# A change to a kernel

A Trainium2 kernel in raw Bass for eight cores. Each change is traced through the code before it is run; then its result is given, and at the end why.

## The inputs

From the reference program:

~~~python
D_MODEL = 2048
BATCH = 2
SEQ = 4096
DEPTH = 1
ROPE_THETA = 500000.0
EPS = 1e-6
A_GROUPS = 8
A_GROUP_DIM = 128
A_WIDTH = A_GROUPS * A_GROUP_DIM
CHUNK = 128
B_HEADS = 8
B_KV_HEADS = 2
B_HEAD_DIM = 128
B_WIDTH = B_HEADS * B_HEAD_DIM
IDX_HEADS = 16
IDX_DIM = 64
TOPK_MAX = 256
Q_BLOCK = 128
M_HEADS = 4
M_HEAD_DIM = 256
M_WIDTH = M_HEADS * M_HEAD_DIM
MEM_LEN = 256
SPLIT_SIZES = (
    A_WIDTH, A_WIDTH, A_WIDTH,
    B_WIDTH, B_KV_HEADS * B_HEAD_DIM, B_KV_HEADS * B_HEAD_DIM,
    B_WIDTH,
    IDX_HEADS * IDX_DIM, IDX_DIM, IDX_HEADS,
    M_WIDTH, M_WIDTH,
    D_MODEL, D_MODEL, D_MODEL,
)
D_IN = sum(SPLIT_SIZES)
SPLIT_OFFSETS = tuple(int(o) for o in np.cumsum(SPLIT_SIZES)[:-1])
def setup_inputs(seed: int = 0) -> dict:
    key = jax.random.key(seed)
    ks = jax.random.split(key, 24)
    f32 = jnp.float32
    nrm = lambda k, shape, scale: jax.random.normal(k, shape, f32) * scale
    L = DEPTH
    return {
        'x': jax.random.normal(ks[0], (BATCH, SEQ, D_MODEL), f32),
        'mem': jax.random.normal(ks[1], (BATCH, MEM_LEN, D_MODEL), f32),
        'positions': jnp.arange(SEQ, dtype=jnp.int32)[None, :]
                     + jax.random.randint(ks[2], (BATCH, 1), 0, 1024, dtype=jnp.int32),
        'norm_gain': 1.0 + nrm(ks[3], (L, D_MODEL), 0.01),
        'w_in': nrm(ks[4], (L, D_MODEL, D_IN), D_MODEL ** -0.5),
        'gmlp_ln_gain': 1.0 + nrm(ks[5], (L, A_WIDTH), 0.01),
        'gmlp_ln_bias': nrm(ks[6], (L, A_WIDTH), 0.01),
        'spatial_w': nrm(ks[7], (L, A_GROUPS, CHUNK, CHUNK), CHUNK ** -0.5),
        'spatial_b': 1.0 + nrm(ks[8], (L, A_GROUPS, CHUNK), 0.1),
        'w_branch_a': nrm(ks[9], (L, A_WIDTH, D_MODEL), A_WIDTH ** -0.5),
        'q_norm_gain': 1.0 + nrm(ks[10], (L, B_HEAD_DIM), 0.01),
        'k_norm_gain': 1.0 + nrm(ks[11], (L, B_HEAD_DIM), 0.01),
        'idx_k_ln_gain': 1.0 + nrm(ks[12], (L, IDX_DIM), 0.01),
        'idx_k_ln_bias': nrm(ks[13], (L, IDX_DIM), 0.01),
        'w_branch_b': nrm(ks[14], (L, B_WIDTH, D_MODEL), B_WIDTH ** -0.5),
        'mem_norm_gain': 1.0 + nrm(ks[15], (L, D_MODEL), 0.01),
        'w_mem_kv': nrm(ks[16], (L, D_MODEL, 2 * M_WIDTH), D_MODEL ** -0.5),
        'mem_q_norm_gain': 1.0 + nrm(ks[17], (L, M_HEAD_DIM), 0.01),
        'mem_k_norm_gain': 1.0 + nrm(ks[18], (L, M_HEAD_DIM), 0.01),
        'w_branch_m': nrm(ks[19], (L, M_WIDTH, D_MODEL), M_WIDTH ** -0.5),
        'w_out': nrm(ks[20], (L, D_MODEL, D_MODEL), D_MODEL ** -0.5),
    }
~~~

## The kernel

This version passes the check below. Parts that the changes do not touch are left out, as marked.

~~~python
import numpy as np
import concourse.bass as bass
import concourse.mybir as mybir
from concourse.bass_utils import run_bass_kernel_spmd
F32 = mybir.dt.float32
BF16 = mybir.dt.bfloat16
I32 = mybir.dt.int32
AF = mybir.ActivationFunctionType
ALU = mybir.AluOpType
AX = mybir.AxisListType
D = 2048
SEQ = 4096
NB = 8
NOWN = NB * 128
# ... lines 15 to 38 left out
    def mark(self, *event):
        self.n += self.step
        self.table[event] = self.n
        return self.sem
    def at(self, *event):
        return self.sem, self.table[event] if self.counted else self.table.get(event, 1)
# ... lines 45 to 54 left out
        before, self.tenant[bank] = self.tenant[bank], drained
# ... lines 56 to 59 left out
class Mem:
# ... lines 61 to 63 left out
    def tile(self, name, free, dtype):
# ... lines 65 to 73 left out
        elif len(free) == 3:
            ap = ap.rearrange("p (a b c) -> p a b c", a=free[0], b=free[1], c=free[2])
        return ap
class Prog:
# ... lines 78 to 84 left out
        self.DVE = self.counter("dve_done")
        self.POOL = self.counter("pool_done")
# ... lines 87 to 107 left out
    def declare(self):
        def di(name, shape, dt=F32):
            return self.nc.dram_tensor(name, list(shape), dt, kind="ExternalInput").ap()
# ... lines 111 to 130 left out
        self.iq_d = self.nc.dram_tensor("iq_rows", [NB, 128, 1024], BF16, kind="Internal").ap()
        self.q_d = self.nc.dram_tensor("q_rows", [NB, 128, 1024], BF16, kind="Internal").ap()
        self.y = self.nc.dram_tensor("y", [NOWN, D], F32, kind="ExternalOutput").ap()
    def plan(self):
        m = self.m = Mem(self.nc)
        self.psum = self.nc.alloc_psum_tensor("ps", [128, 8, 512], F32)
        self.ident = m.tile("ident", [128], BF16)
# ... lines 138 to 142 left out
        self.iwf = m.tile("iwf", [NB, 16], F32)
# ... lines 144 to 190 left out
        self.diag = [m.tile(f"diag{i}", [16, 128], BF16) for i in range(2)]
# ... lines 192 to 214 left out
        self.qb.append(m.tile("qb1", [8, 128], BF16))
        self.zr = [m.tile(f"zr{i}", [512], BF16) for i in range(2)]
        zr_top = m.top
        self.relu.append(m.tile("relu2", [2, 512], BF16))
# ... lines 219 to 227 left out
        self.wbuf_late.append(m.tile("wl1", [16, 512], BF16))
# ... lines 229 to 239 left out
        self.vln = m.tile("vln", [NB, 1024], BF16)
# ... lines 241 to 254 left out
        self.sg.append(m.tile("sg2", [512], F32))
# ... lines 256 to 263 left out
        self.wbuf_late.append(m.tile("wl2", [16, 512], BF16))
# ... lines 265 to 270 left out
        self.wbuf_late.append(m.tile("wl3", [16, 512], BF16))
# ... lines 272 to 284 left out
        b, before = self.banks.take(name, drained)
# ... lines 286 to 303 left out
    def dve_const(self, e):
        e.memset(self.ones, 1.0).then_inc(self.DVE.mark("const", 0), 1)
        e.wait_ge(*self.POOL.at("const", 1))
        e.tensor_copy(out=self.ident, in_=self.identf).then_inc(self.DVE.mark("const", "all"), 1)
# ... lines 308 to 341 left out
    def pe_tr(self, e, t):
        e.wait_ge(*self.DVE.at("k", "xs", t))
        for half in range(2):
# ... lines 345 to 348 left out
            for c in range(8):
                kc = half * 8 + c
                i = e.transpose(out=pb[:, c * 128:(c + 1) * 128], in_=self.xs_of(t)[:, kc * 128:(kc + 1) * 128], identity=self.ident)
# ... lines 352 to 371 left out
    def pe_ktr(self, e, g):
        b, before = self.banks.take(("k", "ktr", g), (self.DVE, "k", "kT", g))
# ... lines 374 to 377 left out
        for h in range(2):
            for tt in range(4):
                i = e.transpose(out=pb[:, h * 512 + tt * 128:h * 512 + (tt + 1) * 128], in_=self.kn[g % 2][:, tt, h * 128:(h + 1) * 128], identity=self.ident)
        i.then_inc(self.PE.mark("k", "ktr", g), 1)
        b, before = self.banks.take(("k", "itr", g), (self.ACT, "k", "ikT", g))
# ... lines 383 to 386 left out
        for tt in range(4):
            i = e.transpose(out=pb[:, tt * 128:(tt + 1) * 128], in_=self.ikd[:, tt, :], identity=self.ident)
# ... lines 389 to 405 left out
    def act_keys(self, e, t):
# ... lines 407 to 411 left out
        if self.own(t):
            e.activation(out=self.iwf[:, t // 4, :], in_=ps[:, 320:336], func=AF.Copy, scale=float(0.25 * 0.125)).then_inc(self.ACT.mark("iw", t // 4), 1)
# ... lines 414 to 453 left out
    def dve_trig(self, e):
# ... lines 455 to 459 left out
        e.tensor_tensor(out=ang, in0=self.posf.unsqueeze(2).to_broadcast([128, 32, 24]), in1=self.row(R_INV).unsqueeze(1).to_broadcast([128, 32, 24]), op=ALU.mult).then_inc(self.DVE.mark("k", "tg", 0), 1)
        e.wait_ge(*self.DVE.at("k", "tg", 0))
        for which in range(2):
# ... lines 463 to 466 left out
            e.tensor_scalar(out=ki, in0=ang, scalar1=1.0 / (2 * PI), scalar2=None, op0=ALU.mult).then_inc(self.DVE.mark("k", "tg", 2 + which), 1)
# ... lines 468 to 470 left out
            e.scalar_tensor_tensor(out=rr, in0=kf, scalar=-2 * PI, in1=ang, op0=ALU.mult, op1=ALU.add).then_inc(self.DVE.mark("k", "tg", 6 + which), 1)
            e.wait_ge(*self.DVE.at("k", "tg", 6 + which))
            e.tensor_scalar(out=rr, in0=rr, scalar1=-PI, scalar2=PI, op0=ALU.max, op1=ALU.min).then_inc(self.DVE.mark("k", "ang", which), 1)
    def dve_xs(self, e, t):
# ... lines 475 to 482 left out
        e.scalar_tensor_tensor(out=self.xs_of(t), in0=self.x[t % 4], scalar=sm[:, 2:3], in1=self.gain, op0=ALU.mult, op1=ALU.mult).then_inc(self.DVE.mark("k", "xs", t), 1)
# ... lines 484 to 499 left out
    def dve_keys(self, e, t):
# ... lines 501 to 509 left out
        for h in range(2):
            e.scalar_tensor_tensor(out=self.kn[g % 2][:, tt, h * 128:(h + 1) * 128], in0=ps[:, h * 128:(h + 1) * 128], scalar=ks[:, 6 + h:7 + h], in1=self.row(R_GK), op0=ALU.mult, op1=ALU.mult).then_inc(self.DVE.mark("k", "kn", t, h), 1)
        e.tensor_scalar(out=self.ikc[g % 2][:, tt, :], in0=ps[:, 256:320], scalar1=ks[:, 0:1], scalar2=ks[:, 5:6], op0=ALU.subtract, op1=ALU.mult).then_inc(self.DVE.mark("k", "ikn", t), 1)
# ... lines 513 to 532 left out
    def pool_rope(self, e, ev, x1, x2, cos, sin, tmp, before):
        a, b, c, d = tmp
        if before is not None:
            e.wait_ge(*self.POOL.at(*before))
        e.tensor_tensor(out=a, in0=x1, in1=cos, op=ALU.mult).then_inc(self.POOL.mark(*ev, "r", 0), 1)
        e.tensor_tensor(out=b, in0=x2, in1=sin, op=ALU.mult).then_inc(self.POOL.mark(*ev, "r", 1), 1)
        e.tensor_tensor(out=c, in0=x2, in1=cos, op=ALU.mult).then_inc(self.POOL.mark(*ev, "r", 2), 1)
        e.tensor_tensor(out=d, in0=x1, in1=sin, op=ALU.mult).then_inc(self.POOL.mark(*ev, "r", 3), 1)
        e.wait_ge(*self.POOL.at(*ev, "r", 3))
        e.tensor_tensor(out=x1, in0=a, in1=b, op=ALU.subtract).then_inc(self.POOL.mark(*ev, "r", 4), 1)
        e.tensor_tensor(out=x2, in0=c, in1=d, op=ALU.add).then_inc(self.POOL.mark(*ev), 1)
    def pool_kv(self, e):
        e.wait_ge(*self.ACT.at("k", "trig", 1))
        e.wait_ge(*self.CONST.at("all"))
        for g in range(8):
            ts = slice(4 * g, 4 * g + 4)
            ikc = self.ikc[g % 2]
            e.wait_ge(*self.DVE.at("k", "ikn", 4 * g + 3))
            e.tensor_tensor(out=ikc, in0=ikc, in1=self.row(R_GIK).unsqueeze(1).to_broadcast([128, 4, 64]), op=ALU.mult).then_inc(self.POOL.mark("k", "ikg", g), 1)
            e.wait_ge(*self.POOL.at("k", "ikg", g))
            e.tensor_tensor(out=ikc, in0=ikc, in1=self.row(R_BIK).unsqueeze(1).to_broadcast([128, 4, 64]), op=ALU.add).then_inc(self.POOL.mark("k", "ikb", g), 1)
            kn = self.kn[g % 2].rearrange("p t (h d) -> p t h d", h=2)
            cosk = self.cos24[:, ts, 0:16].unsqueeze(2).to_broadcast([128, 4, 2, 16])
            sink = self.sin24[:, ts, 0:16].unsqueeze(2).to_broadcast([128, 4, 2, 16])
            tk = [r.rearrange("p (t h d) -> p t h d", t=4, h=2) for r in self.rt]
            self.pool_rope(e, ("k", "rope", g), kn[:, :, :, 0:16], kn[:, :, :, 16:32], cosk, sink, tk, ("k", "irope", g - 1) if g >= 1 else None)
            ti = [r[:, 0:32].rearrange("p (t d) -> p t d", t=4) for r in self.rt]
            self.pool_rope(e, ("k", "irope", g), ikc[:, :, 0:8], ikc[:, :, 8:16], self.cos24[:, ts, 16:24], self.sin24[:, ts, 16:24], ti, ("k", "rope", g))
            e.wait_ge(*self.POOL.at("k", "irope", g))
            if g >= 1:
                e.wait_ge(*self.PE.at("k", "itr", g - 1))
            e.tensor_copy(out=self.ikd.rearrange("p t (y d) -> p t y d", y=2), in_=ikc.unsqueeze(2).to_broadcast([128, 4, 2, 64])).then_inc(self.POOL.mark("k", "ikd", g), 1)
            if g == 4:
                self.pool_w(e, 0, self.w_in, O_IQ, 512, None)
            if g == 5:
                self.pool_w(e, 1, self.w_in, O_IQ + 512, 512, None)
    def q_where(self, u):
        return u // 8, u % 8, slice((u % 8) * 128, (u % 8 + 1) * 128)
    def pe_q(self, e):
        for u in range(32):
            ch, i, qs = self.q_where(u)
            if i == 0:
                e.wait_ge(*self.W[ch % 2].at("w", ch))
            drained = (self.ACT, "q", "n", u) if u < 16 else (self.DVE, "q", "n", u, 3)
            self.pe_proj(e, ("q", "raw", u), drained, lambda k: self.hT[:, k, qs], lambda k: self.wbuf[ch % 2][:, k, :])
            if u == 2:
                self.pe_ktr(e, 7)
            if u >= 2:
# ... lines 581 to 587 stand in the diff
        if before:
            e.wait_ge(*before[0].at(*before[1:]))
        e.wait_ge(*self.POOL.at("q", "rope", u))
        pb = self.bank_bf(b)
        for c in range(4):
            i = e.transpose(out=pb[:, c * 128:(c + 1) * 128], in_=self.qn[u % 4][:, c * 128:(c + 1) * 128], identity=self.ident)
        i.then_inc(self.PE.mark("q", "tr", u), 1)
    def act_q(self, e):
        for u in range(34):
            if u < 32:
                ch, i, qs = self.q_where(u)
                ps = self.bank(self.banks.of(("q", "raw", u)))
                e.wait_ge(*self.PE.at("q", "raw", u))
                if u < 16:
                    if u >= 4:
                        e.wait_ge(*self.PE.at("q", "tr", u - 4))
                    e.activation(out=self.qn[u % 4], in_=ps, func=AF.Copy).then_inc(self.ACT.mark("q", "n", u), 1)
                else:
                    ss = self.qss[u % 2]
                    if u >= 18:
                        e.wait_ge(*self.DVE.at("q", "n", u - 2, 3))
                    for h in range(4):
                        if h == 0:
                            e.wait_ge(*(self.ACT.at("q", "sq", u - 1, 3) if u > 16 else self.ACT.at("k", "ksq", 31, 1)))
                        else:
                            e.wait_ge(*self.ACT.at("q", "sq", u, h - 1))
                        e.activation(out=self.qsq, in_=ps[:, h * 128:(h + 1) * 128], func=AF.Square, scale=float(128 ** -0.5), accum_out=ss[:, h:h + 1]).then_inc(self.ACT.mark("q", "sq", u, h), 1)
                    e.wait_ge(*self.ACT.at("q", "sq", u, 3))
                    e.activation(out=ss[:, 4:8], in_=ss[:, 0:4], func=AF.Sqrt, bias=self.col(C_EPS), scale=1.0).then_inc(self.ACT.mark("q", "sd", u), 1)
            if u == 2:
                self.act_ikT(e, 7)
            if u == 4:
                self.act_sq(e, 32)
                self.act_sd(e, 32)
            if u in (6, 9):
                self.act_hT(e, 32 if u == 6 else 33)
# ... lines 624 to 631 stand in the diff
        pb = self.bank_bf(self.banks.of(("q", "tr", u)))
        e.wait_ge(*self.SPILL[u % 4].at(u - 4))
        e.activation(out=self.qst[u % 4], in_=pb[:, 0:512].rearrange("p (c t) -> p c t", c=4), func=AF.Copy).then_inc(self.ACT.mark("q", "T", u), 1)
    def dve_q(self, e):
        e.tensor_scalar(out=self.gqs, in0=self.row(R_GQ), scalar1=float(128 ** -0.5), scalar2=None, op0=ALU.mult).then_inc(self.DVE.mark("gqs"), 1)
        for u in range(2, 34):
            if u == 2:
                self.dve_kT(e, 7)
            if 16 <= u < 32:
                ps = self.bank(self.banks.of(("q", "raw", u)))
                ss = self.qss[u % 2]
                e.wait_ge(*self.ACT.at("q", "sd", u))
                e.reciprocal(out=ss[:, 8:12], in_=ss[:, 4:8]).then_inc(self.DVE.mark("q", "rs", u), 1)
                e.wait_ge(*self.DVE.at("q", "rs", u))
                e.wait_ge(*self.PE.at("q", "tr", u - 4))
                if u == 16:
                    e.wait_ge(*self.DVE.at("gqs"))
                for h in range(4):
                    e.scalar_tensor_tensor(out=self.qn[u % 4][:, h * 128:(h + 1) * 128], in0=ps[:, h * 128:(h + 1) * 128], scalar=ss[:, 8 + h:9 + h], in1=self.gqs, op0=ALU.mult, op1=ALU.mult).then_inc(self.DVE.mark("q", "n", u, h), 1)
            if u in (4, 7):
                self.dve_xs(e, 32 if u == 4 else 33)
            if u in (6, 9):
                self.dve_hT(e, 32 if u == 6 else 33)
            if u < 18:
                e.wait_ge(*self.PE.at("q", "tr", u - 2))
                if u >= 6:
                    e.wait_ge(*self.SPILL[(u - 2) % 4].at(u - 6))
                pb = self.bank_bf(self.banks.of(("q", "tr", u - 2)))
                e.tensor_copy(out=self.qst[(u - 2) % 4], in_=pb[:, 0:512].rearrange("p (c t) -> p c t", c=4)).then_inc(self.DVE.mark("q", "T", u - 2), 1)
    def sp_q(self, e):
        for u in range(32):
            ch, i, qs = self.q_where(u)
            e.wait_ge(*(self.DVE if u < 16 else self.ACT).at("q", "T", u))
            dst = (self.iq_d if u < 16 else self.q_d)[i, :, ch % 2 * 512:ch % 2 * 512 + 512]
            e.dma_start(out=dst, in_=self.qst[u % 4].rearrange("p c t -> p (c t)")).then_inc(self.SPILL[u % 4].mark(u), 16)
        for u in range(28, 32):
            e.wait_ge(*self.SPILL[u % 4].at(u))
    def pool_q(self, e):
        e.dma_start(out=self.cmnegb, in_=self.cmneg_d).then_inc(self.CM.mark("all"), 16)
        for u in range(32):
            ch, i, qs = self.q_where(u)
            if u in (2, 3):
                self.pool_fill_w(e, u - 2)
            if u in (8, 16):
                self.pool_w(e, ch + 1, self.w_in, O_BQ + (ch - 1) * 512, 512, ("q", "raw", u - 1))
            if u < 16:
                e.wait_ge(*self.ACT.at("q", "n", u))
                nh, hd, f0 = 8, 8, 16
            else:
                e.wait_ge(*self.DVE.at("q", "n", u, 3))
                nh, hd, f0 = 4, 16, 0
            qn = self.qn[u % 4].rearrange("p (h d) -> p h d", h=nh)
            cos = self.cos24[:, 4 * i, f0:f0 + hd].unsqueeze(1).to_broadcast([128, nh, hd])
# ... lines 685 to 690 stand in the diff
        return [(kvh, kt) for kvh in range(2) for kt in range(4 * (i + 1))]
    def idx_back(self, i, n, back):
        n -= back
        while n < 0 and i > 0:
            i -= 1
            n += 8 * (i + 1)
        return (i, n) if n >= 0 else None
    def att_back(self, i, n, back):
        n -= back
        while n < 0 and i > 0:
# ... lines 701 to 711 stand in the diff
        ticks = [("prod0", i, 0)]
        f, done = 0, []
        for n, (c, p) in enumerate(self.idx_steps(i)):
# ... lines 715 to 722 stand in the diff
                ticks.append(masks.pop(0))
            ticks += done
            done = []
            while f * steps < (n + 1 - first) * nu * 16:
                ticks += self.fill_ticks(u0 + f // 16, f % 16)
                if f % 16 == 15:
                    done = [ticks.pop()]
                f += 1
        return ticks + [("S", i, i)] + done
    def fill_ticks(self, u, k):
        ticks = [("fill", u, k)]
        if k == 15:
            if self.fill_load(u) != self.fill_load(u + 1) and self.fill_load(u) + 2 < 16:
                ticks.append(("wf", self.fill_load(u) + 2, 0))
            ticks.append(("filled", u, 0))
        return ticks
    def att_ticks(self, i):
        nt = 4 * (i + 1)
        ticks = [("logit0", i, 0)]
        for n in range(2 * nt):
            ticks.append(("att", i, n))
            if n == nt + 1:
# ... lines 745 to 752 stand in the diff
                u1 = u0 + 2 if i == NB - 2 else u0 + nu
                masks = self.mask_ticks(i)
                for f in range(32):
                    if f % 8 == 0 and masks:
                        order.append(masks.pop(0))
                    order += self.fill_ticks(u1 - 2 + f // 16, f % 16)
            order += self.att_ticks(i)
            if i == NB - 2:
                for f in range(32, 16 * (nu - 2)):
                    order += self.fill_ticks(u0 + f // 16, f % 16)
        return order
    def fill_where(self, u):
        if u < 16:
            return 0, u % 8, slice(u // 8 * 512, (u // 8 + 1) * 512)
        n = u % 16
        return u // 16, n // 2, slice((n % 2) * 512, (n % 2 + 1) * 512)
    def fill_load(self, u):
        return u // 2 if u < 16 else 8 + (u - 16) // 4
    def fill_last(self, q):
        return 2 * q + 1 if q < 8 else 16 + 4 * (q - 8) + 3
    def pool_fill_w(self, e, q):
        if q >= 2:
            e.wait_ge(*self.PE.at("fill", self.fill_last(q - 2)))
        else:
            e.wait_ge(*self.DVE.at("k", "xs", 31))
        col0 = O_BZ + q % 4 * 256 if q < 8 else O_AU + (q - 8) * 256 if q < 12 else O_AZ + (q - 12) * 256
        src = self.w_in.rearrange("(c p) n -> p c n", p=128)[:, :, col0:col0 + 256]
        e.dma_start(out=self.wf[q % 2], in_=src).then_inc(self.WF[q % 2].mark(q), 16)
    def pe_fill(self, e, u, k):
        kind, c, hs = self.fill_where(u)
        if k == 0:
            q = self.fill_load(u)
            if u == 0 or self.fill_load(u - 1) != q:
                e.wait_ge(*self.WF[q % 2].at(q))
            b, before = self.banks.take(("fill", u), (self.ACT, "filled", u), (5, 7)[u % 2])
            if before:
                e.wait_ge(*before[0].at(*before[1:]))
        wc = c % 2 * 128
        i = e.matmul(self.bank(self.banks.of(("fill", u))), lhsT=self.wf[self.fill_load(u) % 2][:, k, wc:wc + 128], rhs=self.hT[:, k, hs], start=(k == 0), stop=(k == 15))
        if k == 15:
            i.then_inc(self.PE.mark("fill", u), 1)
    def act_fill(self, e, u):
        kind, c, hs = self.fill_where(u)
        e.wait_ge(*self.PE.at("fill", u))
        if kind == 2 and u >= 34:
            e.wait_ge(*self.POOL.at("gated", u - 2))
        out = (self.BT[:, c, hs], self.AT[:, c, hs], self.zr[u % 2])[kind]
        e.activation(out=out, in_=self.bank(self.banks.of(("fill", u))), func=AF.Gelu if kind == 1 else AF.Silu).then_inc(self.ACT.mark("filled", u), 1)
    def pool_fill(self, e, u):
        kind, c, hs = self.fill_where(u)
        if kind == 2:
            e.wait_ge(*self.ACT.at("filled", u))
            e.tensor_tensor(out=self.AT[:, c, hs], in0=self.AT[:, c, hs], in1=self.zr[u % 2], op=ALU.mult).then_inc(self.POOL.mark("gated", u), 1)
    def sp_dsa(self, e):
        for i in range(NB + 2):
            if i < NB:
# ... lines 809 to 811 left out
            q = i if i < 2 else i - 2
            if i < 2 or q >= 2:
                if q >= 2:
                    e.wait_ge(*self.PE.at("sum", q - 2, 8 * (q - 1) - 1))
                e.dma_start(out=self.qb[q % 2], in_=self.q_d[q].rearrange("p (c t) -> p c t", c=8)).then_inc(self.Q[q % 2].mark(q), 16)
    def pe_prod(self, e, i, n):
        c, p = self.idx_steps(i)[n]
        b0 = n % 2 * 2
        for sub in range(2):
            b, before = self.banks.take(("prod", i, n, sub), (self.ACT, "relu", i, n), b0 + sub)
            if before:
                e.wait_ge(*before[0].at(*before[1:]))
        for sub in range(2):
            half = slice(sub * 64, (sub + 1) * 64)
            m = e.matmul(self.bank(b0 + sub), lhsT=self.iqb[i % 2][half, p, :], rhs=self.ikT[half, c * 512:(c + 1) * 512], start=True, stop=True)
        m.then_inc(self.PE.mark("prod", i, n), 1)
    def pe_idx(self, e, i, n):
        steps = self.idx_steps(i)
        c, p = steps[n]
        last = c == i
        if p == 0:
            b, before = self.banks.take(("score", i, c), (self.ACT, "S", i, c), (4, 6)[c % 2])
            if before:
                e.wait_ge(*before[0].at(*before[1:]))
        b = self.bank(self.banks.of(("score", i, c)))
        e.wait_ge(*self.ACT.at("relu", i, n))
        if n + 2 < len(steps):
            self.pe_prod(e, i, n + 2)
        for sub in range(2):
            m = e.matmul(b, lhsT=self.diag[i % 2][:, 2 * p + sub, :], rhs=self.relu_of(i, n)[:, sub, :], start=(p + sub == 0), stop=(p == 7 and sub == 1 and not last))
        m.then_inc(self.PE.mark("wsum", i, n), 1)
        if p == 7 and last:
            e.wait_ge(*self.CM.at("all"))
            e.matmul(b, lhsT=self.ident, rhs=self.cmnegb, start=False, stop=True).then_inc(self.PE.mark("masked", i), 1)
    def act_relu(self, e, i, n):
        e.wait_ge(*self.PE.at("prod", i, n))
        back = self.idx_back(i, n, 3)
        if back:
            e.wait_ge(*self.PE.at("wsum", *back))
        b0 = n % 2 * 2
        e.activation(out=self.relu_of(i, n), in_=self.psum[:, b0:b0 + 2, :], func=AF.Relu).then_inc(self.ACT.mark("relu", i, n), 1)
    def relu_of(self, i, n):
        return self.relu[(4 * i * (i + 1) + n) % 3]
    def act_score(self, e, i, c):
        if i >= 2:
# ... lines 857 to 872 stand in the diff
            e.wait_ge(*DVE.at("lm", i))
            e.tensor_tensor(out=self.lmin, in0=self.lmin, in1=Sv, op=ALU.add).then_inc(DVE.mark("lm2", i), 1)
            e.wait_ge(*DVE.at("lm2", i))
            e.tensor_reduce(out=lo0, in_=self.lmin, axis=AX.X, op=ALU.min).then_inc(DVE.mark("lo", i), 1)
        else:
            e.tensor_reduce(out=self.gmax, in_=Sv.rearrange("p (j g) -> p g j", g=TOPK), axis=AX.X, op=ALU.max).then_inc(DVE.mark("gmax", i), 1)
            e.wait_ge(*DVE.at("gmax", i))
            e.tensor_reduce(out=hi0, in_=self.gmax, axis=AX.X, op=ALU.max).then_inc(DVE.mark("hi", i), 1)
            e.tensor_reduce(out=lo0, in_=self.gmax, axis=AX.X, op=ALU.min).then_inc(DVE.mark("lo", i), 1)
        e.wait_ge(*DVE.at("lo", i))
        e.tensor_tensor(out=tmp, in0=lo0, in1=lo0, op=ALU.mult).then_inc(DVE.mark("b1", i), 1)
        e.wait_ge(*DVE.at("b1", i))
        e.scalar_tensor_tensor(out=tmp, in0=hi0, scalar=hi0, in1=tmp, op0=ALU.mult, op1=ALU.add).then_inc(DVE.mark("b2", i), 1)
        e.wait_ge(*DVE.at("b2", i))
        e.tensor_scalar(out=tmp, in0=tmp, scalar1=1.0, scalar2=-1.0e-4, op0=ALU.add, op1=ALU.mult).then_inc(DVE.mark("b3", i), 1)
        e.wait_ge(*DVE.at("b3", i))
        e.tensor_tensor(out=lo0, in0=lo0, in1=tmp, op=ALU.add).then_inc(DVE.mark("b4", i), 1)
        e.wait_ge(*DVE.at("b4", i))
        e.tensor_tensor(out=tmp, in0=hi0, in1=lo0, op=ALU.subtract).then_inc(DVE.mark("b5", i), 1)
        e.wait_ge(*DVE.at("b5", i))
        e.tensor_scalar(out=tmp, in0=tmp, scalar1=1.0e-6, scalar2=None, op0=ALU.add).then_inc(DVE.mark("b6", i), 1)
        e.wait_ge(*DVE.at("b6", i))
        e.tensor_scalar(out=self.wtab, in0=self.pow2, scalar1=tmp, scalar2=None, op0=ALU.mult).then_inc(DVE.mark("b7", i), 1)
        e.wait_ge(*DVE.at("b7", i))
        e.tensor_tensor(out=mid, in0=lo0, in1=self.wtab[:, 0:1], op=ALU.add).then_inc(DVE.mark("mid", i, -1), 1)
        for k in range(NIT):
            e.wait_ge(*DVE.at("mid", i, k - 1))
            e.tensor_scalar(out=self.junkb[:, 0:nk], in0=Sv, scalar1=mid, scalar2=0.0, op0=ALU.is_ge, op1=ALU.add, accum_out=cnt).then_inc(DVE.mark("cnt", i, k), 1)
            e.wait_ge(*DVE.at("cnt", i, k))
            e.tensor_scalar(out=tmp, in0=cnt, scalar1=TOPK - 0.5, scalar2=self.wtab[:, k:k + 1], op0=ALU.is_ge, op1=ALU.mult).then_inc(DVE.mark("up", i, k), 1)
            e.wait_ge(*DVE.at("up", i, k))
            e.scalar_tensor_tensor(out=mid, in0=tmp, scalar=self.wtab[:, k + 1:k + 2], in1=mid, op0=ALU.subtract, op1=ALU.add).then_inc(DVE.mark("mid", i, k), 1)
        e.wait_ge(*DVE.at("mid", i, NIT - 1))
        e.tensor_tensor(out=thr, in0=mid, in1=self.wtab[:, NIT:NIT + 1], op=ALU.subtract).then_inc(DVE.mark("thr", i), 1)
        e.wait_ge(*DVE.at("thr", i))
        nt = 4 * (i + 1)
        n8s = [min(8, nt - c8 * 8) for c8 in range((nt + 7) // 8)]
        for c8 in range(len(n8s) + 1):
            if c8 < len(n8s):
                n8 = n8s[c8]
                if c8 >= 2:
                    e.wait_ge(*self.PE.at("mT", i, c8 - 2))
                e.tensor_scalar(out=self.negc[c8 % 2][:, 0:n8 * 128], in0=S[:, c8 * 1024:c8 * 1024 + n8 * 128], scalar1=thr, scalar2=-30000.0, op0=ALU.is_lt, op1=ALU.mult).then_inc(DVE.mark("negc", i, c8), 1)
            if c8 >= 1:
                d, n8 = c8 - 1, n8s[c8 - 1]
                e.wait_ge(*self.PE.at("mT", i, d))
                if i >= 1 and d == 0:
                    e.wait_ge(*self.PE.at("sum", i - 1, 8 * i - 1))
                pb = self.bank_bf(self.banks.of(("mT", i, d)))
                e.tensor_copy(out=self.negmT[:, d * 8:d * 8 + n8, :], in_=pb[:, 0:n8 * 128].rearrange("p (c t) -> p c t", c=n8)).then_inc(DVE.mark("negmT", i, d), 1)
    def pe_mask(self, e, i, c8):
        n8 = min(8, 4 * (i + 1) - c8 * 8)
        b, before = self.banks.take(("mT", i, c8), (self.DVE, "negmT", i, c8), (6, 7 if i < NB - 2 else 4)[c8 % 2])
# ... lines 926 to 929 left out
        for t8 in range(n8):
            m = e.transpose(out=pb[:, t8 * 128:(t8 + 1) * 128], in_=self.negc[c8 % 2][:, t8 * 128:(t8 + 1) * 128], identity=self.ident)
        m.then_inc(self.PE.mark("mT", i, c8), 1)
    def pe_logit(self, e, i, n):
        kvh, kt = self.att_steps(i)[n]
        b, before = self.banks.take(("logit", i, n), (self.ACT, "P", i, n), n % 4)
        if before:
            e.wait_ge(*before[0].at(*before[1:]))
        lg4 = self.bank(b).rearrange("p (h t) -> p h t", h=4)
        e.matmul(lg4, lhsT=self.kT[:, kvh, kt * 128:(kt + 1) * 128], rhs=self.qb[i % 2][:, 4 * kvh:4 * kvh + 4, :], start=True, stop=False)
        e.wait_ge(*self.DVE.at("negmT", i, kt // 8))
        e.matmul(lg4, lhsT=self.ident, rhs=self.negmT[:, kt, :].unsqueeze(1).to_broadcast([128, 4, 128]), start=False, stop=True).then_inc(self.PE.mark("logit", i, n), 1)
    def pe_att(self, e, i, n):
        nt = 4 * (i + 1)
        kvh, kt = self.att_steps(i)[n]
        if kt == 0:
            for name, bank in (("o", (7, 5)[kvh]), ("os", (4, 6)[kvh])):
                b, before = self.banks.take((name, i, kvh), (self.ACT, name, i, kvh), bank)
                if before:
                    e.wait_ge(*before[0].at(*before[1:]))
        e.wait_ge(*self.ACT.at("P", i, n))
        if n + 4 < 2 * nt:
            self.pe_logit(e, i, n + 4)
        e.matmul(self.bank((7, 5)[kvh]), lhsT=self.Vt[:, kt, kvh * 128:(kvh + 1) * 128], rhs=self.Pb[n % 4], start=(kt == 0), stop=(kt == nt - 1))
        e.matmul(self.bank((4, 6)[kvh]), lhsT=self.ones, rhs=self.Pb[n % 4], start=(kt == 0), stop=(kt == nt - 1)).then_inc(self.PE.mark("sum", i, n), 1)
    def act_p(self, e, i, n):
        e.wait_ge(*self.PE.at("logit", i, n))
        back = self.att_back(i, n, 4)
        if back:
            e.wait_ge(*self.PE.at("sum", *back))
        e.activation(out=self.Pb[n % 4], in_=self.bank(self.banks.of(("logit", i, n))), func=AF.Exp).then_inc(self.ACT.mark("P", i, n), 1)
    def act_fin(self, e, i, kvh):
        e.wait_ge(*self.PE.at("sum", i, 4 * (i + 1) * (kvh + 1) - 1))
        if i + kvh >= 1:
            e.wait_ge(*self.POOL.at("BT", *((i, 0) if kvh else (i - 1, 1))))
        e.activation(out=self.osb, in_=self.bank((7, 5)[kvh]), func=AF.Copy).then_inc(self.ACT.mark("o", i, kvh), 1)
        e.activation(out=self.rsum, in_=self.bank((4, 6)[kvh]), func=AF.Ln).then_inc(self.ACT.mark("os", i, kvh), 1)
        e.wait_ge(*self.ACT.at("os", i, kvh))
        e.activation(out=self.rsum, in_=self.rsum, func=AF.Exp, scale=-1.0).then_inc(self.ACT.mark("rs", i, kvh), 1)
    def pool_fin(self, e, i, kvh):
        e.wait_ge(*self.ACT.at("rs", i, kvh))
        e.tensor_tensor(out=self.osb, in0=self.osb, in1=self.rsum, op=ALU.mult).then_inc(self.POOL.mark("on", i, kvh), 1)
        e.wait_ge(*self.POOL.at("on", i, kvh))
        e.wait_ge(*self.ACT.at("filled", 7 if i < 4 else 15))
        four = lambda ap: ap.rearrange("p (h t) -> p h t", h=4)
        bt = self.BT[:, 4 * kvh:4 * kvh + 4, i * 128:(i + 1) * 128]
        e.tensor_tensor(out=bt, in0=four(self.osb), in1=bt, op=ALU.mult).then_inc(self.POOL.mark("BT", i, kvh), 1)
    def pe_dsa(self, e):
# ... lines 978 to 984 stand in the diff
                self.pe_idx(e, i, n)
            elif kind == "mask":
                self.pe_mask(e, i, n)
            elif kind == "fill":
                self.pe_fill(e, i, n)
            elif kind == "logit0":
                e.wait_ge(*self.Q[i % 2].at(i))
                for m in range(4):
                    self.pe_logit(e, i, m)
            elif kind == "att":
                self.pe_att(e, i, n)
    def act_dsa(self, e):
        for kind, i, n in self.dsa_order():
            if kind == "idx":
                self.act_relu(e, i, n)
            elif kind == "S":
                self.act_score(e, i, n)
            elif kind == "att":
                self.act_p(e, i, n)
            elif kind == "fin":
                self.act_fin(e, i, n)
# ... lines 1006 to 1018 stand in the diff
            elif kind == "wf":
                self.pool_fill_w(e, i)
            elif kind == "mask" and i == NB - 1 and n == 0:
                self.pool_weight(e, "km", 0)
                self.pool_weight(e, "vm", 0)
    def weights(self):
        w = {}
        w["km", 0] = (0, self.w_mkv, 0, ("fill", 47))
        w["vm", 0] = (1, self.w_mkv, 1024, ("masked", 7))
        w["mq", 0] = (2, self.w_in, O_MQ, ("sum", 7, 63))
        w["km", 1] = (0, self.w_mkv, 512, ("km", "raw", 1, 1))
        w["vm", 1] = (1, self.w_mkv, 1536, ("vm", 0, 1))
        w["mq", 1] = (0, self.w_in, O_MQ + 512, ("km", "raw", 3, 1))
        w["mz", 0] = (1, self.w_in, O_MZ, ("vm", 1, 1))
        w["mz", 1] = (2, self.w_in, O_MZ + 512, ("mq", "raw", 3, 1))
        w["av", 0] = (0, self.w_in, O_AV, ("mq", "raw", 7, 1))
        w["av", 1] = (1, self.w_in, O_AV + 512, ("M", "z", 7))
        for q in range(12):
            col = (O_GB, O_GM, O_GA)[q % 3] + q // 3 * 512
            free = ("y", 8 * (q - 2) + 7) if q >= 3 else (("M", "z", 15), ("A", "v", 7, 0), ("A", "v", 7, 1))[q]
            w["g", q] = (2 if q == 0 else (q + 1) % 2, self.w_in, col, free)
        for q in range(4):
            w["out", q] = ((3, 1, 0, 3)[q], self.w_out, q * 512, (None, ("y", 87), ("y", 95), ("out", 7))[q])
        return w
    def pool_weight(self, e, *name):
        slot, dram, col0, free = self.weights()[name]
        if free is not None:
            e.wait_ge(*self.PE.at(*free))
        src = dram.rearrange("(c p) n -> p c n", p=128)[:, :, col0:col0 + 512]
        e.dma_start(out=self.wbuf_late[slot], in_=src).then_inc(self.WL[slot].mark(*name), 16)
    def w_buf(self, *name):
        return self.wbuf_late[self.weights()[name][0]]
    def pe_weight(self, e, *name):
        e.wait_ge(*self.WL[self.weights()[name][0]].at(*name))
    def gate_where(self, n):
        return n // 8, n // 2, slice((n % 2) * 512, (n % 2 + 1) * 512)
    def gate_on_vector(self, n):
        return (n // 2 % 4 + n % 2) % 2 == 0
    def gate_sig(self, n):
        return self.DVE if self.gate_on_vector(n) else self.POOL
    def pe_gate_unit(self, e, site, n):
        ch, c, hs = self.gate_where(n)
        if n % 8 == 0:
            self.pe_weight(e, "mz", ch)
        w, wc = self.w_buf("mz", ch), (c % 4) * 128
# ... lines 1064 to 1069 left out
    def dve_gate_unit(self, e, site, XT, n, after=None):
        if self.gate_on_vector(n):
# ... lines 1072 to 1075 left out
            e.tensor_tensor(out=XT[:, c, hs], in0=XT[:, c, hs], in1=self.zr[n % 4], op=ALU.mult).then_inc(self.DVE.mark(site, "gated", n), 1)
    def pool_gate_unit(self, e, site, XT, n, after=None):
        if not self.gate_on_vector(n):
# ... lines 1079 to 1082 left out
            e.tensor_tensor(out=XT[:, c, hs], in0=XT[:, c, hs], in1=self.zr[n % 4], op=ALU.mult).then_inc(self.POOL.mark(site, "gated", n), 1)
# ... lines 1084 to 1091 left out
        b, before = self.banks.take((site, "ss", u), (self.ACT, site, "ln", u))
# ... lines 1093 to 1116 left out
    def dve_mnorm(self, e, site, u):
        n = self.norm_width(site)
        e.wait_ge(*self.ACT.at(site, "rstd", u))
        for dc in range(2):
            dst = self.kmT[:, 2 * u + dc, :] if site == "km" else self.mqT[:, 2 * (u // 2) + dc, self.half_of(u)]
            gain = self.col(C_GMK0 + dc) if site == "km" else self.gms[:, dc:dc + 1]
            e.scalar_tensor_tensor(out=dst, in0=self.bank(self.banks.of((site, "raw", u, dc)))[:, 0:n], scalar=gain, in1=self.msd[u % 2][:, 0:n], op0=ALU.mult, op1=ALU.mult).then_inc(self.DVE.mark(site, "n", u, dc), 1)
# ... lines 1124 to 1157 left out
        b, before = self.banks.take(("ms", u), (self.ACT, "mln", u))
# ... lines 1159 to 1249 left out
    def dve_mem(self, e):
        e.tensor_scalar(out=self.gms[:, 0:2], in0=self.col(C_GMQ0, 2), scalar1=float(256 ** -0.5), scalar2=None, op0=ALU.mult).then_inc(self.DVE.mark("gms"), 1)
# ... lines 1252 to 1254 left out
        for u in range(8):
            for dc in range(2):
                e.wait_ge(*self.PE.at("mo", u, dc))
                e.wait_ge(*self.ACT.at("mrs", u))
                e.tensor_tensor(out=self.MT[:, 2 * (u // 2) + dc, self.half_of(u)], in0=self.bank(self.banks.of(("mo", u, dc))), in1=self.msd[u % 2], op=ALU.mult).then_inc(self.DVE.mark("MT", u, dc), 1)
# ... lines 1260 to 1272 left out
    def sp_gmlp(self, e):
        e.wait_ge(*self.PE.at("sum", NB - 1, 8 * NB - 1))
# ... lines 1275 to 1278 left out
    def pool_gmlp(self, e):
# ... lines 1280 to 1283 left out
        for i in range(NB):
            t1 = self.vt[i % 3]
            e.wait_ge(*self.DVE.at("vn", i))
            e.tensor_tensor(out=t1, in0=t1, in1=self.lng, op=ALU.mult).then_inc(self.POOL.mark("vg", i), 1)
# ... lines 1288 to 1292 left out
    def pe_gmlp(self, e):
        for i in range(NB):
# ... lines 1295 to 1311 left out
    def act_gmlp(self, e):
        for i in range(NB):
# ... lines 1314 to 1321 left out
    def dve_gmlp(self, e):
        e.wait_ge(*self.POOL.at("tril"))
        e.tensor_copy(out=self.wsT, in_=self.wsf).then_inc(self.DVE.mark("wsT"), 1)
        for i in range(NB):
# ... lines 1326 to 1336 left out
            e.tensor_scalar(out=self.vt[i % 3], in0=self.gv, scalar1=sm[:, 12:13], scalar2=sm[:, 15:16], op0=ALU.subtract, op1=ALU.mult).then_inc(self.DVE.mark("vn", i), 1)
            if i >= 2:
                self.dve_sg(e, i - 2)
    def dve_sg(self, e, i):
# ... lines 1341 to 1344 left out
        for gh in range(2):
# ... lines 1346 to 1349 left out
            e.tensor_tensor(out=self.AT[:, gh * 4:(gh + 1) * 4, qs], in0=t1.rearrange("p (g t) -> p g t", g=4), in1=self.AT[:, gh * 4:(gh + 1) * 4, qs], op=ALU.mult).then_inc(self.DVE.mark("sgu", i, gh), 1)
# ... lines 1351 to 1377 left out
    def pe_merge(self, e):
        for n in range(96):
# ... lines 1380 to 1384 left out
            if n == 0:
                e.wait_ge(*self.POOL.at("BT", NB - 1, 1))
# ... lines 1387 to 1398 left out
    def act_merge(self, e):
        for n in range(96):
            e.wait_ge(*self.PE.at("g", n))
            if n == 0:
                e.wait_ge(*self.DVE.at("vn", NB - 1))
# ... lines 1404 to 1406 left out
    def dve_merge(self, e):
        for n in range(96):
# ... lines 1409 to 1419 left out
            e.tensor_tensor(out=dst, in0=self.bank(self.banks.of(("y", n))), in1=self.sg[n % 3], op=ALU.mult).then_inc(self.DVE.mark("gy", n), 1)
            if n == 1:
                self.dve_sg(e, 7)
    def out_where(self, n):
        dch, i = n // NB, n % NB
# ... lines 1425 to 1528 left out
def _get_prog():
    if not _PROG:
        _PROG.append(build_program())
    return _PROG[0]
def make_in_maps(x, mem, positions, norm_gain, w_in, gmlp_ln_gain, gmlp_ln_bias, spatial_w, spatial_b, w_branch_a,
# ... lines 1534 to 1558 left out
    for c in range(8):
        b, j = c // 4, c % 4
        own = np.concatenate([np.arange((j + 4 * i) * 128, (j + 4 * i + 1) * 128) for i in range(NB)])
        tiles = [[4 * i + j] + [4 * i + q for q in range(4) if q != j] for i in range(NB)]
        order = np.concatenate([np.arange(t * 128, (t + 1) * 128) for grp in tiles for t in grp])
        cm = np.zeros((128, 4, 128), np.float32)
        for n, q in enumerate(tiles[0]):
            if q > j:
                cm[:, n, :] = NEG
            elif q == j:
                cm[:, n, :] = np.where(tt[None, :] <= tt[:, None], 0.0, NEG)
        m = dict(shared)
        m["xall"] = np.ascontiguousarray(x[b][order])
        m["xown"] = np.ascontiguousarray(x[b][own])
        m["pos"] = np.ascontiguousarray(positions[b][order].reshape(32, 128).T)
        m["memx"] = mem[b]
        m["cmneg"] = cm.reshape(128, 512)
        in_maps.append(m)
    return in_maps
def kernel(**inputs):
# ... lines 1579 to 1582 left out
    for c in range(8):
        b, j = c // 4, c % 4
        yc = np.asarray(res.results[c]["y"])
        for i in range(NB):
# ... lines 1587 to 1589 left out
~~~

## The check

Each version is built for the chip and then run in the instruction-level simulator with its race detector on. The run must end, and the outputs must be finite and agree with the reference within bounds. A version can fail by a data race, a semaphore race, a deadlock, NaN or inf, wrong values, a read of memory that it has not written, or a refusal by the build. The simulator fills memory that was never written with NaN and refuses most reads of bytes that still belong to an earlier tile.

## Change 1, to the kernel above

~~~diff
--- before.py
+++ after.py
@@ -581,7 +581,11 @@
                 self.pe_qtr(e, u - 2)
             if u in (6, 9):
                 self.pe_tr(e, 32 if u == 6 else 33)
-        self.pe_qtr(e, 30)
+        for u in range(self.QFILL):
+            for k in range(16):
+                self.pe_fill(e, u, k)
+            if u == 1:
+                self.pe_qtr(e, 30)
         self.pe_qtr(e, 31)
     def pe_qtr(self, e, u):
         b, before = self.banks.take(("q", "tr", u), (self.DVE, "q", "T", u) if u < 16 else (self.ACT, "q", "T", u))
@@ -624,8 +628,12 @@
             if u == 7:
                 self.act_sq(e, 33)
                 self.act_sd(e, 33)
+            if u == 32:
+                self.act_fill(e, 0)
+                self.act_fill(e, 1)
             if u >= 18:
                 self.act_qT(e, u - 2)
+        self.act_fill(e, 2)
     def act_qT(self, e, u):
         ch, i, qs = self.q_where(u)
         e.wait_ge(*self.PE.at("q", "tr", u))
@@ -685,6 +693,7 @@
             sin = self.sin24[:, 4 * i, f0:f0 + hd].unsqueeze(1).to_broadcast([128, nh, hd])
             tmp = [r[:, u % 2 * 64:u % 2 * 64 + 64].rearrange("p (h d) -> p h d", h=nh) for r in self.rt]
             self.pool_rope(e, ("q", "rope", u), qn[:, :, 0:hd], qn[:, :, hd:2 * hd], cos, sin, tmp, ("q", "rope", u - 2) if u >= 2 else ("k", "ikd", 7))
+        self.pool_fill_w(e, 2)
     def idx_steps(self, i):
         return [(c, p) for c in range(i + 1) for p in range(8)]
     def att_steps(self, i):
@@ -701,11 +710,12 @@
             i -= 1
             n += 8 * (i + 1)
         return (i, n) if n >= 0 else None
-    FILL = (2, 4, 2, 2, 3, 4, 4, 4, 23)
+    QFILL = 3
+    FILL = (0, 3, 2, 2, 3, 4, 4, 4, 23)
     def mask_ticks(self, i):
         return [("mask", i, c8) for c8 in range((4 * (i + 1) + 7) // 8)]
     def idx_ticks(self, i):
-        u0, nu = sum(self.FILL[:i]), self.FILL[i]
+        u0, nu = self.QFILL + sum(self.FILL[:i]), self.FILL[i]
         masks = self.mask_ticks(i - 2) if i >= 2 else []
         first = 8 if i >= 2 else 0
         steps = 8 * (i + 1) - first
@@ -715,8 +725,6 @@
             ticks.append(("idx", i, n))
             if p == 1 and c > 0:
                 ticks.append(("S", i, c - 1))
-            if n == 8 and i < NB - 1:
-                ticks.append(("diag", i + 1, 0))
             if n == 0 and i >= 3:
                 ticks.append(("fin", i - 3, 1))
             if p % 2 == 1 and masks:
@@ -745,8 +753,8 @@
                 ticks.append(("fin", i, 0))
         return ticks + ([("fin", i, 1)] if i + 3 >= NB else [])
     def dsa_order(self):
-        order = [("diag", 0, 0), ("diag", 1, 0)] + self.idx_ticks(0) + self.idx_ticks(1)
-        u0, nu = sum(self.FILL[:NB]), self.FILL[NB]
+        order = self.idx_ticks(0) + self.idx_ticks(1)
+        u0, nu = self.QFILL + sum(self.FILL[:NB]), self.FILL[NB]
         for i in range(NB):
             order += self.idx_ticks(i + 2) if i + 2 < NB else []
             if i >= NB - 2:
@@ -857,16 +865,18 @@
             e.wait_ge(*self.DVE.at("negc", i - 2, (4 * (i - 1) + 7) // 8 - 1))
         e.wait_ge(*(self.PE.at("masked", i) if c == i else self.PE.at("wsum", i, 8 * c + 7)))
         e.activation(out=self.Sb[i % 2][:, c * 512:(c + 1) * 512], in_=self.bank(self.banks.of(("score", i, c))), func=AF.Copy).then_inc(self.ACT.mark("S", i, c), 1)
-    def pool_diag(self, e, i):
+    def dve_diag(self, e, i):
         if i >= 2:
             e.wait_ge(*self.PE.at("masked", i - 2))
-        e.tensor_tensor(out=self.diag[i % 2], in0=self.ident.unsqueeze(1).to_broadcast([128, 16, 128]), in1=self.iwf[:, i, :].unsqueeze(2).to_broadcast([128, 16, 128]), op=ALU.mult).then_inc(self.POOL.mark("diag", i), 1)
+        e.tensor_tensor(out=self.diag[i % 2], in0=self.ident.unsqueeze(1).to_broadcast([128, 16, 128]), in1=self.iwf[:, i, :].unsqueeze(2).to_broadcast([128, 16, 128]), op=ALU.mult).then_inc(self.DVE.mark("diag", i), 1)
     def dve_bis(self, e, i):
         S, nk = self.Sb[i % 2], 512 * (i + 1)
         Sv = S[:, 0:nk]
         hi0, lo0, mid, cnt, tmp, thr = (self.bis[:, j:j + 1] for j in range(6))
         DVE = self.DVE
         e.wait_ge(*self.ACT.at("S", i, i))
+        if i + 2 < NB:
+            self.dve_diag(e, i + 2)
         if i == 0:
             e.tensor_reduce(out=hi0, in_=Sv, axis=AX.X, op=ALU.max).then_inc(DVE.mark("hi", i), 1)
             e.tensor_scalar(out=self.lmin, in0=Sv, scalar1=-1.0e29, scalar2=2.0e30, op0=ALU.is_lt, op1=ALU.mult).then_inc(DVE.mark("lm", i), 1)
@@ -978,7 +988,7 @@
         for kind, i, n in self.dsa_order():
             if kind == "prod0":
                 e.wait_ge(*self.IQ[i % 2].at(i))
-                e.wait_ge(*self.POOL.at("diag", i))
+                e.wait_ge(*self.DVE.at("diag", i))
                 self.pe_prod(e, i, 0)
                 self.pe_prod(e, i, 1)
             elif kind == "idx":
@@ -1006,13 +1016,13 @@
             elif kind == "filled":
                 self.act_fill(e, i)
     def dve_dsa(self, e):
+        self.dve_diag(e, 0)
+        self.dve_diag(e, 1)
         for i in range(NB):
             self.dve_bis(e, i)
     def pool_dsa(self, e):
         for kind, i, n in self.dsa_order():
-            if kind == "diag":
-                self.pool_diag(e, i)
-            elif kind == "fin":
+            if kind == "fin":
                 self.pool_fin(e, i, n)
             elif kind == "filled":
                 self.pool_fill(e, i)
~~~

### Trace

1. The diff, hunk by hunk.
- `pe_q`: the lone `pe_qtr(e, 30)` becomes fills 0 and 1, qtr 30, fill 2, then qtr 31. Touches banks 5 and 7, `wf`, `hT`.
- `act_q`: `act_fill` 0 and 1 at u = 32 ahead of `act_qT(30)`, and `act_fill(2)` after the loop. Touches `BT`.
- `pool_q`: `pool_fill_w(e, 2)` at the end, into `wf[0]`.
- `QFILL = 3`, a new `FILL`, and `u0` offset by QFILL in two places.
- The "diag" ticks go from `idx_ticks` and `dsa_order`.
- `pool_diag` becomes `dve_diag` with a DVE mark. It is called twice at the start of `dve_dsa` and in `dve_bis(i)` for i+2.
- `pe_dsa` waits on DVE "diag"; the Pool branch is removed.

2. Fill counts. The old FILL sums to 48. The new one is 0+3+2+2+3+4+4+4+23 = 45, plus 3 is 48. `idx_ticks(0)` has nu = 0, so `while f * steps < 0` never runs. `idx_ticks(1)` has u0 = 3 and makes fills 3, 4, 5. `idx_ticks(2)` starts at 6, as before (2+4). Every unit is made once.

3. Weight loads. Fills 0 and 1 use load 0 in `wf[0]`, fills 2 and 3 load 1 in `wf[1]`; both loads are issued in `pool_q` at u = 2 and 3. Formerly the tick of fill 1 emitted load 2. That tick is gone; is load 2 lost? `pool_q` now issues it, waiting for PE ("fill", 1). The tick of fill 3 (load 1 against load 2) emits load 3, which waits for fill 3. Fill 2 does not test `WF[1]` through u == 0, but `fill_load(1)` = 0 differs from 1, so it waits; fill 3 follows on the same PE queue. Each load is issued once and in order on its semaphore.

4. Does the Pool wait for fill 1 close a cycle? It stands after rope 31. PE reaches fills 0 and 1 after raw 31 and qtr 29, which need ropes up to 29. Pool blocks nothing those fills need. No cycle.

5. PSUM banks near the tail. PE order is raw 31, tr 29, fill 0 (bank 5), fill 1 (bank 7), tr 30, fill 2 (bank 5), tr 31. ACT order is qT 29, fill 0, fill 1, qT 30, qT 31, fill 2. Could tr 31 land on bank 5? It would then wait for ("filled", 2), which ACT issues after qT 31: a deadlock. The selection code of `take` is left out. If unnamed takes rotate over eight banks, the 32 key tiles contribute a multiple of 8, the ktr and itr takes 16, `pe_tr` of 32 and 33 four, and raw 0 to 31 with tr 0 to 30 make 63. 83 mod 8 is 3, so tr 30 gets bank 2 and tr 31 bank 3. If named takes also advance the pointer, tr 31 gets 6. Neither is 5. This count rests on a rotation that is not printed.

6. Earlier tenants under that rotation: bank 5 held tr 27, drained by ACT T 27; bank 7 held tr 28, drained by ACT T 28; fill 2 finds fill 0, drained by ACT "filled" 0. All three drains precede what ACT blocks on, and `pe_fill` waits on the `before` event at k = 0. A fill writes one full 512-column fp32 bank and starts with `start=(k == 0)`, so the written bits are cleared there. Fill 3 later takes bank 7 from fill 1 through the same tenant record. The Trainium skill's PSUM page makes two engines in one bank and quadrant an error; these drain waits separate them.

7. `act_fill(0)` writes `BT[:, 0, 0:512]`. Formerly PE fill 0 came after tr 31, so ACT then knew rope 31. Now it knows raw 31 and tr 29 only. If `BT` shared bytes with `rt`, `qn` or `gqs`, that would be new exposure. The plan lines placing `BT` are left out, so nothing printed supports an overlap. `BT` itself is next read by `pool_fin`, which still waits for "filled" 7 or 15; those follow 0 to 2 on ACT.

8. `dve_diag` inputs. `ident` was written by DVE "const all"; does an earlier wait order this same-engine read? DVE has since waited on PE transposes, which needed that identity. `iwf` was written by ACT mark "iw" in the key phase. DVE waited on ACT ("q", "sd", 31), a later value of the same ACT counter, and the ScalarE queue is strict FIFO. So both inputs are covered without Pool's former waits.

9. Legality: bf16 `ident` broadcast, fp32 `iwf` broadcast, bf16 out, all SBUF on 128 partitions, so both inputs start in one quadrant. The DVE hang over different start quadrants does not apply. The output is SBUF, so the narrow-PSUM-write rule does not apply.

10. First use of the `diag` bytes. DVE writes 0 and 1 after `dve_q`, knowing at least raw 31 and tr 27. Pool formerly wrote them after rope 31. Placements are left out, so an alias with a Pool scratch stays open but unsupported.

11. Reuse. In `dve_bis(i)`, after `ACT.at("S", i, i)`, `dve_diag(i + 2)` waits PE ("masked", i) and overwrites `diag[i % 2]`. S(i, i) itself waited for "masked" i, and the wsum matmuls of step i precede "masked" on PE. For i = 0 it writes diag 2 into slot 0; for i = 5, diag 7 into slot 1; i = 6 and 7 write none. No write-after-read gap.

12. Does `prod0` of i+2 waiting on DVE form a cycle? Diag i+2 needs bis(i) begun, so bis(i−1) ended. That needs masks of i−1, which PE issues in `idx_ticks(i + 1)`, and sums of i−2 from `att_ticks(i - 2)`. Both precede `idx_ticks(i + 2)`. Middle case i = 3: prod0(5) needs bis(2), whose masks are in idx 4 and whose sum wait is att 1, both earlier. Last case: prod0(7) needs bis(4), with masks in idx 6. S(i, i) is in idx i, earlier still. ACT's score wait on negc(i−2) looks back only. No cycle.

13. Removed ticks. The Pool loop loses "diag" only, and its "fin", "wf" and "mask" branches stand. The PE wait names DVE "diag", marked 0 to 7 once each: two in `dve_dsa`, six in `dve_bis`.

14. Weighing: the counts, loads, order and marks all close. The riskiest new access is the `diag` write on the Vector engine, closed for its inputs by the wait on ACT ("q", "sd", 31) and for reuse by `PE.at("masked", i - 2)`. Unseen placements and the bank rotation leave some doubt. The forecast is a pass.

Verdict before the run: it passes the check (chance of passing: 79 in 100).

### Result

The version passed the check.

## Why change 1 passed

A near version deadlocked:

~~~text
DeadlockException: Deadlock detected!
simulate(): machine quiescent with 5 timeline(s) still parked — deadlock:
  Core 0: PE waits for ACT, ACT waits for PE.
  Core 0: PE is stuck at I-2900 (EventSemaphore, just before kernel.py:797): act_done (Sem101) is 359 and must be >= 361. ACT I-13368 (Activation, kernel.py:640) would add 1, but comes 2 instructions after I-13366, where ACT is stuck; 928 more instructions would add to it.
[cut]
~~~

From that version to this one:

~~~diff
--- before.py
+++ after.py
@@ -629,8 +629,10 @@
                 self.act_sq(e, 33)
                 self.act_sd(e, 33)
+            if u == 32:
+                self.act_fill(e, 0)
+                self.act_fill(e, 1)
             if u >= 18:
                 self.act_qT(e, u - 2)
-        for u in range(self.QFILL):
-            self.act_fill(e, u)
+        self.act_fill(e, 2)
     def act_qT(self, e, u):
         ch, i, qs = self.q_where(u)
~~~

The tightest place is the end of the query phase. `pe_fill` takes its bank from `(5, 7)[u % 2]`, so fill 2 needs bank 5 while fill 0 holds it, and waits for ("filled", 0). PE issues fill 0, fill 1, `pe_qtr(e, 30)`, fill 2, then `pe_qtr(e, 31)`. ScalarE must therefore drain fill 0 before it blocks on ("q", "tr", 31). The `if u == 32:` block does this: `act_fill` 0 and 1 run before `act_qT` 30 and 31, and `act_fill(e, 2)` follows both.

The near version ran all three fills after the loop. Its numbers fit one pair. ACT stands at 359, two instructions ahead of an Activation adding 1, matching the tr wait, SPILL wait and copy of `act_qT`. That copy, for u = 31, gives 360; ("filled", 0) gives 361, PE's target. PE held fill 2 for ACT, while ACT held for tr 31 behind fill 2 on PE. The message names the engines, the values and two source lines. Counted through the diffs, line 797 of the near version is the matmul of `pe_fill` and line 640 is the copy in `act_qT`, so the events are these.

The deciding rule comes from the code and the message: PE and ACT each take their own list in order, and a drain that PE awaits must precede, on ACT, any wait for later PE work. Neither version was run on a chip.

The trace in hindsight. The forecast was right. Step 6 decided it: fill 2 "finds fill 0, drained by ACT "filled" 0", and that drain precedes what ACT blocks on. Step 5, and the bank holders in step 6, rested on a guessed rotation in the left-out body of `take`. Steps 7 and 10 left placements of `BT` and `diag` open; the pass shows no conflict there under the simulator. Step 14 named the `diag` write as riskiest, while the near run broke at the fill drain.

To carry over. When work sharing two fixed PSUM banks is moved into another phase's tail, write both engines' orders side by side and check that each drain the producer awaits comes before the consumer's waits on the producer's later work.
